# A change to a kernel

A Trainium2 kernel in raw Bass. Each change is traced through the code before it is run; then its result is given, and at the end why.

## The inputs

From the reference program:

~~~python
D_MODEL = 1024
BATCH = 1
SEQ = 1024
DEPTH = 1
GRID_W = 64
CTX_LEN = 256
EPS = 1e-6
MLA_HEADS = 4
MLA_Q_LORA = 256
MLA_KV_LORA = 128
MLA_NOPE = 128
MLA_ROPE = 64
MLA_V = 128
MLA_WIDTH = MLA_HEADS * MLA_V
ROPE_BASE = 10000.0
ATTN_BLOCK = 128
HG_HEADS = 4
HG_K = 128
HG_V = 64
HG_WIDTH = HG_HEADS * HG_V
HG_CHUNK = 64
FN_GROUPS = 4
FN_GROUP_DIM = 64
FN_WIDTH = FN_GROUPS * FN_GROUP_DIM
MIX_WIDTH = MLA_WIDTH + HG_WIDTH + FN_WIDTH
FFN_HIDDEN = -(-8 * D_MODEL // (3 * 256)) * 256
O_CQ = 0
O_CKV = O_CQ + MLA_Q_LORA
O_KR = O_CKV + MLA_KV_LORA
O_HQ = O_KR + MLA_ROPE
O_HFF = O_HQ + HG_HEADS * HG_K
O_HFB = O_HFF + HG_HEADS * HG_K
O_HI = O_HFB + HG_HEADS * HG_K
O_HG = O_HI + HG_WIDTH
O_FN = O_HG + HG_WIDTH
IN_WIDTH = O_FN + FN_WIDTH
HEAD_DIM = 64
MIX_WIDTH_2 = D_MODEL
ATTN_HEADS = 6
ATTN_KV_HEADS = 2
ATTN_GROUP = ATTN_HEADS // ATTN_KV_HEADS
ATTN_WIDTH = ATTN_HEADS * HEAD_DIM
ATTN_KV_WIDTH = ATTN_KV_HEADS * HEAD_DIM
WINDOW = 128
BLOCK_Q = 128
def setup_inputs(seed=0):
    out = dict(first_inputs(seed))
    for name, value in second_inputs(seed + 1).items():
        if name != "x":
            out[name + "_2"] = value
    return out
def setup_inputs(seed=0):
    import zlib
    import numpy as np
    out = dict(_drawn_inputs(seed))
    spreads = {}
    factors = {'ctx': 4.06,
     'norm1_g': 5.566,
     'norm2_g': 3.125,
     'q_norm_g': 8.0,
     'kv_norm_g': 8.0,
     'hg_norm_g': 8.0,
     'attn_q_norm_2': 6.173,
     'attn_k_norm_2': 5.729,
     'attn_sinks_2': 59.68,
     'rwkv_k_k_2': 73.348,
     'rwkv_ln_b_2': 33.71,
     'mem_norm_g_2': 6.994,
     'mem_q_norm_2': 8.0,
     'mem_k_norm_2': 8.0,
     'conv_b_2': 11.948,
     'rel_bias_2': 4.845,
     'rwkv_w2_2': 8.0,
     'rwkv_a2_2': 3.13,
     'rwkv_k_a_2': 4.911,
     'rwkv_ln_w_2': 6.316,
     'ffn_norm_g_2': 2.743}
    for name, (base, spread) in spreads.items():
        noise = np.random.default_rng([zlib.crc32(name.encode()), seed]).standard_normal(out[name].shape)
        drawn = base * np.exp(spread * noise) if base else spread * noise
        out[name] = __import__('jax').numpy.asarray(drawn.astype(out[name].dtype))
    for name, factor in factors.items():
        out[name] = (out[name] * factor).astype(out[name].dtype)
    return out
~~~

## The kernel

This version passes the check below. Parts that the changes do not touch are left out, as marked.

~~~python
import math
from contextlib import ExitStack
import concourse.bass as bass
from concourse import mybir
F32 = mybir.dt.float32
F32R = mybir.dt.float32r
COLS = 53184
U8 = mybir.dt.uint8
I32 = mybir.dt.int32
ALU = mybir.AluOpType
ACT = mybir.ActivationFunctionType
AX = mybir.AxisListType.X
# ... lines 13 to 15 left out
SLOT = 2048
# ... lines 17 to 19 left out
    at = 0
# ... lines 21 to 38 left out
        self.by = None
    def __call__(self, key=None):
# ... lines 41 to 47 left out
    def at(self, key):
        return self.sem, self.counts.get(key, 0) if self.plan.counting else self.counts[key]
# ... lines 50 to 54 left out
    def wait_ge(self, sem, count):
        if self.seen.get(id(sem), 0) < count:
            self.seen[id(sem)] = count
            self.eng.wait_ge(sem, count)
class Silent:
    def matmul(self, *a, **k):
        return self
# ... lines 62 to 80 left out
def emit(nc, D, ctx):
# ... lines 82 to 84 left out
    def rounded(at, n=1):
# ... lines 86 to 92 left out
    class Region:
        def __init__(self, at, end=COLS):
            self.at, self.end = at, end
        def take(self, n):
            a = self.at
            self.at += -(-n // 8) * 8
            assert self.at <= self.end, self.at
            return a
        def tile(self, n):
            return cols(self.take(n), n)
# ... lines 103 to 105 left out
    product = sig("product")
    a_evac, a_hi, a_sq, a_rstd, a_norm = sig("a_evac"), sig("a_hi"), sig("a_sq"), sig("a_rstd"), sig("a_norm")
    a_gate, a_exp, a_step = sig("a_gate"), sig("a_exp"), sig("a_step")
    v_evac, v_lo, v_norm, v_res = sig("v_evac"), sig("v_lo"), sig("v_norm"), sig("v_res")
    v_soft, v_gate, v_state, v_step = sig("v_soft"), sig("v_gate"), sig("v_state"), sig("v_step")
    evac = (a_evac, v_evac)
    ring_in = [sig(f"ring_in{i}", 16) for i in range(NSLOT)]
    tile_in = [sig(f"tile_in{i}", 16) for i in range(8)]
    tile_out = [[sig(f"tile_out{i}_{a}", 16) for a in (0, 512)] for i in range(8)]
    p_sum, p_mask, p_gate = sig("p_sum"), sig("p_mask"), sig("p_gate")
    c_in = sig("c_in", 16)
    const_in, bias_in, skew_out, table_in = sig("const_in", 16), sig("bias_in", 16), sig("skew_out", 16), sig("table_in", 16)
    out_done = sig("out_done", 16)
    of_pe = [product]
    of_act = [a_evac, a_hi, a_sq, a_rstd, a_norm, a_gate, a_exp, a_step]
    of_pool = [p_sum, p_mask, p_gate]
    of_dve = [v_evac, v_lo, v_norm, v_res, v_soft, v_gate, v_state, v_step]
    low = Region(0)
# ... lines 124 to 128 left out
    ring_at = low.take(SLOT * NSLOT)
    ring = [cols(ring_at + SLOT * i, SLOT) for i in range(NSLOT)]
    mod = low.tile(96)
    mix0 = low.take(8192)
    mix = cols(mix0, 8192)
    H = low.at
    FT = H + 8192
# ... lines 136 to 138 left out
    mlo = rounded(mix0, 8)
    mixt = [cols(mix0 + k * 1024, 1024) for k in range(8)]
    hhi = rounded(FT, 8)
# ... lines 142 to 150 left out
    def fetch(name, src):
        fetch_at[name] = len(fetches)
        fetches.append(src)
    for m in range(0, 16, 2):
        fetch(("mod", m), D["w_mod"][m // 2])
    for i in range(3):
        fetch(("wi", i), D["w_in"][i])
    fetch("uq", D["w_uq"])
    fetch("ukv", D["w_ukv"])
    for m in range(16, 48, 2):
        fetch(("mod", m), D["w_mod"][m // 2])
    fetch(("wi", 3), D["w_in"][3])
    fetch("hi", D["w_i"])
# ... lines 164 to 169 stand in the diff
        split_at[name] = len(split_of)
        split_of.append((fetch_at[of], c, n))
        if home is None:
            home = turn_of_home[0]
            turn_of_home[0] = 1 - home
        split_home[name] = home
        split_before[name] = in_home.get(home)
        in_home[home] = name
    def fetch_ffn(tag, w_out, w_gu, w_dn):
        for i in range(4):
            fetch(("wo", tag, i), w_out[i])
            for j in range(2):
                split(("wo", tag, 2 * i + j), ("wo", tag, i), 1024 * j,
                      home=("out", 2 * i + j) if 2 * i + j < 7 else turn_of_home[0])
        turn_of_home[0] = 1 - turn_of_home[0]
        for m in range(22):
            fetch(("gu", tag, m), w_gu[m])
            for j in range(2):
                split(("gu", tag, m, j), ("gu", tag, m), 1024 * j, home=("out", 0) if m == 1 and j == 0 else None)
        for part in range(3):
            for m in range(8):
                fetch(("dn", tag, part, m), w_dn[part][m])
                split(("dn", tag, part, m), ("dn", tag, part, m), 0, 1024 if part < 2 else 768,
                      home=("last", m) if part == 2 and tag == 1 and m not in (0, 5) else None)
    def fetch_pj(lo_, hi_):
        for i in range(lo_, hi_):
            fetch(("pj", i), D["w_in2"][i])
# ... lines 197 to 200 left out
    fetch("va", D["w_va"])
    split(("va",), "va", 0)
    fetch("mk", D["w_mk"])
    fetch("mv", D["w_mv"])
# ... lines 205 to 209 left out
    def slot(name, c=0, n=SLOT):
        return ring[fetch_at[name] % NSLOT][:, c:c + n]
    def landed(name):
        i = fetch_at[name]
        return ring_in[i % NSLOT].at(i)
    def releases(name, *by):
        freed_by[fetch_at[name]] = by
    bank_of = {}
    def bank(key, n=512):
        b = bank_of[key]
        return ps[:, b * 512:b * 512 + n]
    stage_end = {}
    r0 = Region(H + 16384)
    ohr, relb, bst = r0.tile(384), r0.tile(6), r0.tile(2304)
    WORK = H + 10240
    hc = cols(FT, 2048)
    hct = [hc[:, k * 256:(k + 1) * 256] for k in range(8)]
    r0 = Region(WORK)
# ... lines 228 to 232 left out
    cq, cosb, sinb = mix[:, 4096:6144], mix[:, 6144:7168], mix[:, 7168:8192]
    cqt = [cq[:, 0:1024], cq[:, 1024:2048]]
    r1 = Region(WORK)
# ... lines 236 to 243 left out
    Pb = [mix[:, 6144:7424], ckv]
    Tb = [rb, cq[:, 0:1280]]
    units = [(hh, qb) for hh in range(4) for qb in range(8)]
    r3 = Region(WORK)
    masks = r3.tile(14 * 32).bitcast(U8)
    wide_masks = mix[:, 4096:5888].bitcast(I32)
    it = r3.tile(2560)
    O = mix[:, 6144:8192]
    qs = [r3.tile(1024), r3.tile(1024)]
    zs_at = r3.at
    zs = [[r3.tile(TT) for d in range(2)] for _ in range(2)]
# ... lines 255 to 270 stand in the diff
    stage_at = r5.take(1024)
    stage = cols(stage_at, 1024)
    acts = [cols(a, 1024) for a in act_at]
    act_lo = [rounded(a)[0] for a in act_at]
    homes = {0: (wh[0], wl[0]), 1: (wh[1], wl[1])}
    for m in range(7):
        homes["out", m] = act_lo[8 + 2 * m], act_lo[9 + 2 * m]
    for n_, m in enumerate((1, 2, 3, 4, 6, 7)):
        homes["last", m] = act_lo[2 * n_], act_lo[2 * n_ + 1]
    r5 = Region(stage_at, COLS - 4096)
    sq_t = [r5.tile(512), r5.tile(512)]
    acc_t, rb_t = r5.tile(512), r5.tile(512)
    r5 = Region(act_at[12], act_at[16])
# ... lines 284 to 289 left out
    r6 = Region(FT, H2)
# ... lines 291 to 299 left out
    va_T = mix[:, 0:1024]
    r7 = Region(FT + 1536 + 8)
    Pb_7 = [r7.tile(1536), r7.tile(1536)]
    assert r7.at <= FT + 1536 + 8 + 2048 + 3072
# ... lines 304 to 308 left out
    r8 = Region(FT, H2)
# ... lines 310 to 318 left out
    r9 = Region(r8.at)
    r8 = Region(H, FT)
# ... lines 321 to 328 left out
    assert r9.at <= COLS - 4096
    r8 = Region(ring_at, ring_at + SLOT * NSLOT)
    halves = [[r8.tile(512) for _ in range(6)] for _ in range(2)]
    r8 = Region(COLS - 4096)
# ... lines 333 to 335 left out
    def blk(x, L):
        return x[:, 0:1024].rearrange("p (n two l) -> p n two l", two=2, l=L)
# ... lines 338 to 340 left out
    def parts_of(hh):
        return [(6 + 3 * hh + i, what, n_, a, n) for i, what in enumerate(PARTS)
                for n_, (a, n) in enumerate(TB if what == "q" else TTB)]
# ... lines 344 to 374 left out
    def stage_over(seq, *stage):
        for other in ("pe", "act", "dve"):
            if (other, *stage) in stage_end:
                seq.wait_ge(*stage_end[(other, *stage)])
    def tensor_program(pe):
        M = pe.eng
        freed = {}
        turn = {}
        def claim(key, b, *by):
            for s, k in freed.get(b, ()):
                pe.wait_ge(*s.at(k))
            freed[b] = by
            bank_of[key] = b
            return ps[:, b * 512:b * 512 + 512]
        def next_of(banks):
            banks = tuple(banks)
            turn[banks] = turn.get(banks, -1) + 1
            return banks[turn[banks] % len(banks)]
        ALL = range(8)
        def dot(o, pairs):
            for n, (lhs, rhs) in enumerate(pairs):
                ins = M.matmul(o, lhs, rhs, start=n == 0, stop=n == len(pairs) - 1)
            return ins
# ... lines 398 to 433 left out
        def mla_inputs():
            for tile, width, of in ((0, T, "cq"), (1, T, "cq"), (2, TT, "ckv"), (3, TT, "kr"), (4, T, "kr")):
                pe.wait_ge(*landed(("wi", tile // 2)))
# ... lines 437 to 455 left out
            pe.wait_ge(*landed("uq"))
# ... lines 457 to 467 left out
            pe.wait_ge(*landed("ukv"))
# ... lines 469 to 518 left out
        def hgrn():
            HK, H8, HP, HO = ((0, 1), (2, 3)), ((0, 1), (2, 3)), (4, 5), (6, 7)
            def block(hh, tile, what, n_, a, n):
                name = ("wi", tile // 2)
                pe.wait_ge(*landed(name))
# ... lines 524 to 526 left out
                dot(o[:, 0:n], [(w[:, k * 128:k * 128 + 128], hsrc(k, a, n)) for k in range(8)]).then_inc(*product(key))
                if tile % 2:
                    releases(name, (product, key))
            def feed():
                pe.wait_ge(*landed("hi"))
                w = slot("hi")
                for c in range(10):
                    key = ("hi", c)
                    o = claim(key, next_of(HP), (evac[c % 2], key))
                    dot(o[:, 0:256], [(hsrc(k, c * 128, 128), w[:, k * 256:k * 256 + 256]) for k in range(8)]
                        ).then_inc(*product(key))
                    yield
                releases("hi", (product, key))
# ... lines 540 to 550 left out
                for m in range(2):
                    name = ("wi", 9)
                    pe.wait_ge(*landed(name))
                    w = slot(name, 1024 * m, 1024)
                    for a in (0, 512):
                        key = ("hg", m, a)
                        o = claim(key, next_of(HP), (a_evac, key))
                        dot(o, [(w[:, k * 128:k * 128 + 128], hsrc(k, a, 512)) for k in range(8)]).then_inc(*product(key))
# ... lines 559 to 561 left out
                    if m == 1:
                        releases(name, (product, key))
                        continue
                    pe.wait_ge(*landed("fn"))
                    w = slot("fn")
                    for c in range(8):
                        key = ("fn", c)
                        o = claim(key, next_of(HP), (evac[c % 2], key))
                        dot(o[:, 0:256], [(hsrc(k, c * 128, 128), w[:, k * 256:k * 256 + 256]) for k in range(8)]
# ... lines 571 to 573 left out
                    releases("fn", (product, key))
            def direction(hh, d):
# ... lines 576 to 589 left out
                pe.wait_ge(*a_evac.at(("hin", hh, "q", 512)))
# ... lines 591 to 596 left out
                for n_, (a, n) in enumerate(TTB):
# ... lines 598 to 603 left out
                for n_, (a, n) in enumerate(TTB):
# ... lines 605 to 638 left out
            def heads(d):
                for _ in range(14 * d):
                    yield
                for hh in range(4):
                    yield from direction(hh, d)
            for part in parts_of(0)[:5]:
# ... lines 645 to 650 stand in the diff
                    key = ("ot", m, half)
                    o = claim(key, next_of(ALL), (v_evac, key))
                    for j in range(4):
                        c = half * 4 + j
# ... lines 655 to 692 stand in the diff
                            for k in range(2)]).then_inc(*product(key))
        def out_projection(tag):
            for a in (0, 512):
                for m in range(8):
                    name = ("wo", tag, m)
                    key = (*name, a)
                    pe.wait_ge(*v_lo.at(("w", name)))
                    o = claim(key, next_of(ALL), (v_res, key))
                    dot3(o, name, 8, hhi, mlo, a, 512,
                         (lambda k: (("mix", tag), (k, a))) if m == 0 else None).then_inc(*product(key))
# ... lines 703 to 706 left out
        def up_1():
            def block(m, half, a):
# ... lines 709 to 711 left out
                o = claim(key, next_of(ALL),
                          (v_gate, ("act", 1, m) if a else ("act0", m)) if half else (a_evac, key))
                dot3(o, name, 8, hhi, hlo, a, 512, low_h(1, a) if m == half == 0 else None).then_inc(*product(key))
# ... lines 715 to 724 left out
        def up_2():
# ... lines 726 to 734 left out
            def half_of(name, a, low=None):
                b = held[name]
                return dot3(ps[:, b * 512 + a:b * 512 + a + 512], name, 8, hhi, hlo, a, 512, low)
            first = []
            for n_ in range(3):
                first.append(begin(n_ // 2, n_ % 2))
# ... lines 741 to 751 left out
        def down(tag):
            def block(part, m, a):
# ... lines 754 to 757 left out
                o = claim(key, next_of(ALL), (v_res, key))
                dot3(o, name, nk, hhi, act_lo[8 * part:], a, 512,
# ... lines 760 to 774 left out
        def second_inputs():
            def block(name, a):
                pe.wait_ge(*v_lo.at(("w", name)))
                key = (*name, a)
                o = claim(key, next_of(ALL), (evac[a // 512], key))
# ... lines 780 to 784 left out
            def head_sums(tag, j, width):
                pe.wait_ge(*a_sq.at(tag))
                for a, n in split_blocks(width):
                    o = claim(("sum", tag, a), next_of(ALL), (a_rstd, ("ln", tag, a)))
# ... lines 789 to 802 left out
            for n_, a in enumerate((0, 512)):
# ... lines 804 to 809 left out
            pe.wait_ge(*landed("mk"))
# ... lines 811 to 819 left out
            pe.wait_ge(*landed("mv"))
# ... lines 821 to 900 left out
        def rwkv():
            BP, BF = (4, 5), (6, 7)
            def prepare(s):
# ... lines 904 to 906 left out
                if s == 0:
                    pe.wait_ge(*table_in.at("rst"))
# ... lines 909 to 943 left out
            def group(s, j):
# ... lines 945 to 975 left out
                for Lv in (2, 4, 8, 16, 32):
                    pe.wait_ge(*p_mask.at(("am", g_, Lv)))
                    if Lv > 2:
                        pe.wait_ge(*a_evac.at(("tt", g_, Lv // 2)))
# ... lines 980 to 1001 left out
                pe.wait_ge(*a_evac.at(("tt", g_, 32)))
                pe.wait_ge(*a_evac.at(("tok", s, 0)))
# ... lines 1004 to 1013 left out
                pe.wait_ge(*a_evac.at(("tok", s, 2)))
# ... lines 1015 to 1035 left out
            def finish(s):
# ... lines 1037 to 1073 left out
                pe.wait_ge(*a_evac.at(("ry", s)))
# ... lines 1075 to 1109 left out
    def scalar_program(act):
        A = act.eng
        def split(name):
            i, c, w_ = split_of[split_at[name]]
            act.wait_ge(*ring_in[i % NSLOT].at(i))
            if split_before[name] is not None:
                act.wait_ge(*product.at(last_use(split_before[name])))
            A.activation(homes[split_home[name]][0][:, 0:w_], ring[i % NSLOT][:, c:c + w_],
                         ACT.Copy).then_inc(*a_hi(("w", name)))
        def high(tag, k, x, hi):
            A.activation(hi, x, ACT.Copy).then_inc(*a_hi((tag, k)))
# ... lines 1121 to 1134 left out
        def half_squares(key, k, src, sq, acc, scale=1.0):
# ... lines 1136 to 1143 left out
        def copy(key, out, in_):
            act.wait_ge(*product.at(key))
            A.activation(out, in_, ACT.Copy).then_inc(*a_evac(key))
        def start_and_norm():
            act.wait_ge(*c_in.at("c"))
# ... lines 1149 to 1152 left out
            for k in range(8):
                act.wait_ge(*tile_in[k].at(("x", k)))
                squares("x", k, hxt[k], 1024, sq_0)
            tile_roots("x", 8, 1024, rx, 1.0 / 1024, eps)
            act.wait_ge(*table_in.at("ctx"))
# ... lines 1158 to 1167 left out
        def mla_inputs():
# ... lines 1169 to 1174 left out
            for m in range(2):
                act.wait_ge(*v_evac.at(("in", m, 512)))
                act.wait_ge(*a_evac.at(("in", m, 0)))
# ... lines 1178 to 1181 left out
            act.wait_ge(*a_evac.at(("in", 2, 1024)))
# ... lines 1183 to 1192 left out
        def attention():
            scale = 1.0 / math.sqrt(192)
            for u in range(34):
                if 1 <= u < 33:
                    w = u - 1
                    for n_, (a, n) in enumerate(TTB):
# ... lines 1199 to 1209 left out
                if u >= 2 and u % 2 == 0:
                    hh, qb = units[u - 2]
                    copy(("o", u - 2), mix[:, hh * 1024 + qb * 128:hh * 1024 + qb * 128 + 128], bank(("o", u - 2), 128))
        def hgrn():
            def block(hh, tile, what, n_, a, n):
                key = ("hin", hh, what, a)
                if evac_of(what, n_) is not a_evac:
# ... lines 1217 to 1219 left out
                if what == "q":
                    act.wait_ge(*product.at(key))
                    A.activation(qs[hh % 2][:, a:a + n], bank(key, n), ACT.Silu).then_inc(*a_evac(key))
                else:
                    copy(key, zs[hh % 2][what == "b"][:, a:a + n], bank(key, n))
            def feed():
# ... lines 1226 to 1240 left out
                for m in range(2):
                    for a in (0, 512):
# ... lines 1243 to 1245 left out
                        A.activation(zg[:, m * 1024 + a:m * 1024 + a + 512], bank(key), ACT.Silu).then_inc(*a_evac(key))
# ... lines 1247 to 1249 left out
                    if m == 1:
                        continue
                    for c in range(8):
                        if c % 2 == 0:
                            copy(("fn", c), fn[:, c * 256:c * 256 + 256], bank(("fn", c), 256))
                        yield
                        yield
            def direction(hh, d):
# ... lines 1258 to 1260 left out
                for n_, (a, n) in enumerate(TTB):
# ... lines 1262 to 1289 left out
                for n_, (a, n) in enumerate(TTB):
# ... lines 1291 to 1302 left out
                yield
            def heads(d):
                for _ in range(14 * d):
                    yield
                for hh in range(4):
                    yield from direction(hh, d)
# ... lines 1309 to 1323 stand in the diff
                                 scale=1.0 - 2 * j).then_inc(*a_evac(("dft", j, m)))
# ... lines 1325 to 1338 stand in the diff
            for a in (0, 512):
                key = ("tail", tag, a)
                if a:
                    act.wait_ge(*product.at(("sums", "tail", tag, 0)))
                for k in range(8):
                    act.wait_ge(*v_res.at(("wo", tag, k, a)))
# ... lines 1345 to 1350 left out
                for k in range(8):
                    act.wait_ge(*v_norm.at(("h", tag, k, a)))
                    act.wait_ge(*product.at(("wo", tag, 7, a)))
                    A.activation(hhi[k][:, a:a + 512], hxt[k][:, a:a + 512], ACT.Identity,
                                 bias=mcol(3, k) if shift else 0.0).then_inc(*a_hi((("h", tag), k, a)))
        def up_1():
            def gate(m, a):
                key = ("gu", 1, m, 0, a)
                act.wait_ge(*product.at(key))
                A.activation(acts[m][:, a:a + 512], bank(key), ACT.Silu).then_inc(*a_evac(key))
# ... lines 1361 to 1374 left out
        def up_2():
            for m in range(22):
                for half, x in ((0, stage), (1, acts[m])):
# ... lines 1378 to 1393 left out
                    A.activation(x, bank(name, 1024), ACT.Identity, bias=v("cb", mm),
                                 scale=v("cw", 88 + mm)).then_inc(*a_evac(name))
# ... lines 1396 to 1398 left out
        def act_high(tag, part, a):
            for k in range(8 if part < 2 else 6):
# ... lines 1401 to 1403 left out
                high(("act", tag, part), (k, a), acts[8 * part + k][:, a:a + 512], hhi[k][:, a:a + 512])
# ... lines 1405 to 1421 left out
        def fin_half(a):
# ... lines 1423 to 1437 left out
            for k in range(8):
                act.wait_ge(*v_norm.at(("h2", k, a)))
                high("h2", (k, a), hxt[k][:, a:a + 512], h2[k][:, a:a + 512])
        def second_inputs():
# ... lines 1442 to 1450 left out
            def head_tile(i, j, *before):
# ... lines 1452 to 1454 left out
                act.wait_ge(*a_evac.at(("pj", i, 0)))
# ... lines 1456 to 1468 left out
            act.wait_ge(*table_in.at("mem"))
# ... lines 1470 to 1482 left out
        def windows():
            for u in range(18):
                if 1 <= u < 17:
                    w = u - 1
                    n_ = len(key_blocks(w))
                    for g0 in range(0, n_, 4):
                        if (w + g0 // 4) % 2 == 0:
                            w_ = min(4, n_ - g0) * 128
                            if w > 1:
                                act.wait_ge(*product.at(("wo", w - 2)))
# ... lines 1493 to 1515 left out
        def raws(ns):
            for n_ in ns:
# ... lines 1518 to 1525 left out
                A.activation(raw[n_], bank(name, 1024), ACT.Copy, scale=omu[:, m:m + 1]).then_inc(*a_evac(name))
                yield
        def rwkv():
# ... lines 1529 to 1531 left out
            def prepare(s):
# ... lines 1533 to 1539 left out
                for i, dst, bcol in ((0, sg, v("w0", p)), (1, aa, v("a0", p))):
                    key = ("lo", s, i)
                    act.wait_ge(*product.at(key))
                    A.activation(dst, bank(key), ACT.Sigmoid, bias=bcol).then_inc(*a_evac(key))
                yield
                if s > 2:
                    act.wait_ge(*v_step.at(("mix", s - 3)))
# ... lines 1547 to 1596 left out
            def finish(s):
                for _ in range(8):
                    yield
                if s:
                    act.wait_ge(*v_step.at(("mix", s - 1)))
# ... lines 1602 to 1639 left out
    def vector_program(dve):
        V = dve.eng
        def split(name):
            n = split_at[name]
            i, c, w_ = split_of[n]
            hi, lo_ = homes[split_home[name]]
            dve.wait_ge(*a_hi.at(("w", name)))
            V.tensor_tensor(lo_[:, 0:w_], ring[i % NSLOT][:, c:c + w_], hi[:, 0:w_].bitcast(F32),
                            ALU.subtract).then_inc(*v_lo(("w", name)))
            if n + 1 == len(split_of) or split_of[n + 1][0] != i:
                freed_by[i] = ((v_lo, ("w", name)),)
        def low_part(tag, k, x, hi, lo_):
            dve.wait_ge(*a_hi.at((tag, k)))
            V.tensor_tensor(lo_, x, hi.bitcast(F32), ALU.subtract).then_inc(*v_lo((tag, k)))
        def copy(key, out, in_):
            dve.wait_ge(*product.at(key))
            V.tensor_copy(out, in_).then_inc(*v_evac(key))
# ... lines 1657 to 1660 left out
        def modulation(m, nc_):
            name = ("mod", m - m % 2)
            dve.wait_ge(*landed(name))
# ... lines 1664 to 1705 left out
        def mla_inputs():
# ... lines 1707 to 1709 left out
            dve.wait_ge(*table_in.at("rope"))
# ... lines 1711 to 1760 left out
        def hgrn():
            dve.wait_ge(*table_in.at("masks"))
# ... lines 1763 to 1769 left out
            def feed():
# ... lines 1771 to 1787 left out
                for c in range(8):
                    if c % 2:
                        copy(("fn", c), fn[:, c * 256:c * 256 + 256], bank(("fn", c), 256))
                    yield
                    yield
            def direction(hh, d):
# ... lines 1794 to 1842 left out
                dve.wait_ge(*a_evac.at(("hin", hh, "q", 512)))
                V.tensor_tensor(Qh[d], Qh[d], q, ALU.mult).then_inc(*v_gate(("qh", hh, d)))
                for n_, (a, n) in enumerate(TTB):
# ... lines 1846 to 1892 left out
            def heads(d):
                for _ in range(14 * d):
                    yield
                for hh in range(4):
                    yield from direction(hh, d)
# ... lines 1898 to 1910 stand in the diff
                    dve.wait_ge(*product.at(key))
                    dve.wait_ge(*a_evac.at(("hg", m, 512 * half)))
                    a = m * 1024 + half * 512
# ... lines 1914 to 1930 stand in the diff
            if gate is None:
                V.tensor_tensor(x, bank(key), x, ALU.add).then_inc(*v_res(key))
            else:
                V.scalar_tensor_tensor(x, bank(key), gate, x, ALU.mult, ALU.add).then_inc(*v_res(key))
        def low_h(tag, k, a, shift):
            x, hi = hxt[k][:, a:a + 512], hhi[k][:, a:a + 512].bitcast(F32)
# ... lines 1937 to 1942 left out
        def out_projection(tag, gate, gain, shift):
            def norm(a):
                for k in range(9):
                    if k < 8:
                        dve.wait_ge(*tile_out[k][a // 512].at(("save", tag, k, a)))
# ... lines 1948 to 1959 stand in the diff
                        split(("wo", tag, m + 1))
                    if a == 0 and m == 7:
                        split(("gu", tag, 0, 0))
                    if a == 0:
                        dve.wait_ge(*tile_in[m].at(("res", tag, m)))
                    residual(("wo", tag, m, a), m, a, gate(m))
# ... lines 1966 to 1970 left out
        def up_1():
            def gated(m, a):
                key = ("gu", 1, m, 1, a)
                dve.wait_ge(*product.at(key))
                dve.wait_ge(*a_evac.at(("gu", 1, m, 0, a)))
# ... lines 1976 to 1992 left out
        def up_2():
            for m in range(22):
                for half, x in ((0, stage), (1, acts[m])):
# ... lines 1996 to 2008 left out
                    dve.wait_ge(*a_evac.at(name))
# ... lines 2010 to 2017 left out
        def act_low(tag, part, a):
            for k in range(8 if part < 2 else 6):
                low_part(("act", tag, part), (k, a), acts[8 * part + k][:, a:a + 512], hhi[k][:, a:a + 512],
                         act_lo[8 * part + k][:, a:a + 512])
        def down(tag, gate):
            for part in range(3):
                act_low(tag, part, 512)
                for m in range(8):
# ... lines 2026 to 2029 left out
                    if part == 0:
                        dve.wait_ge(*tile_in[m].at(("act", tag, m)))
# ... lines 2032 to 2046 left out
        def fin_half(a):
# ... lines 2048 to 2052 left out
            for k in range(9):
# ... lines 2054 to 2056 left out
                if k:
                    low_part("h2", (k - 1, a), hxt[k - 1][:, a:a + 512], h2[k - 1][:, a:a + 512],
# ... lines 2059 to 2082 left out
        def windows():
# ... lines 2084 to 2086 left out
            for u in range(18):
                if 1 <= u < 17:
                    w = u - 1
                    n_ = len(key_blocks(w))
                    for g0 in range(0, n_, 4):
                        if (w + g0 // 4) % 2:
                            w_ = min(4, n_ - g0) * 128
                            if w > 1:
                                dve.wait_ge(*product.at(("wo", w - 2)))
# ... lines 2096 to 2136 left out
        def raws(ns):
            for n_ in ns:
# ... lines 2139 to 2148 left out
                dve.wait_ge(*a_evac.at(name))
# ... lines 2150 to 2152 left out
        def rwkv():
            def prepare(s):
# ... lines 2155 to 2171 left out
                dve.wait_ge(*a_evac.at(("lo", s, 1)))
                V.tensor_tensor(Bh, Ah, aa, ALU.mult).then_inc(*v_step())
                yield
                if s == 0:
                    dve.wait_ge(*table_in.at("rst"))
# ... lines 2177 to 2221 left out
            def group(s, j):
# ... lines 2223 to 2234 left out
                if s == 0:
                    dve.wait_ge(*table_in.at("rmask"))
# ... lines 2237 to 2280 left out
            def finish(s):
# ... lines 2282 to 2284 left out
                bonus = mix[:, 3072 + p * 1024 + 512 * hf:3072 + p * 1024 + 512 * hf + 512]
# ... lines 2286 to 2315 left out
                V.tensor_tensor(bonus, y_f, ggs[s % 3], ALU.mult).then_inc(*v_step(("mix", s)))
# ... lines 2317 to 2326 left out
        hgrn()
        stage_done(dve, ("dve", "hgrn", 0))
        readout_and_fourier()
        stage_done(dve, ("dve", "mixed", 1))
# ... lines 2331 to 2347 left out
    def gpsimd_program(pool):
        G = pool.eng
        G.dma_start(c_both, D["c"]).then_inc(*c_in("c"))
        G.dma_start(vec, D["vecs"]).then_inc(*const_in())
        G.dma_start(cols(NVEC8, 384), D["cst"]).then_inc(*const_in("cst"))
        G.dma_start(ohr[0:33, :], D["onehot"]).then_inc(*bias_in())
        G.dma_start(relb[0:33, :], D["relb"]).then_inc(*bias_in("relb"))
        for k in range(8):
            G.dma_start(hxt[k], D["xT"][128 * k:128 * k + 128, :]).then_inc(*tile_in[k](("x", k)))
        G.dma_start(hc.rearrange("p (k t) -> p k t", k=8),
                    D["ctxT"].rearrange("(k p) t -> p k t", p=128)).then_inc(*table_in("ctx"))
        pool.wait_ge(*evac[0].at(("skew", 4)))
        pool.wait_ge(*evac[1].at(("skew", 5)))
        G.dma_start(D["skew"].rearrange("h (q m) -> q h m", m=384),
                    bst.rearrange("p (h m) -> p h m", h=6)).then_inc(*skew_out(0))
        pool.wait_ge(*table_in.at("ctx"))
        G.dma_start(cosb, D["rope"][0]).then_inc(*table_in())
# ... lines 2365 to 2370 stand in the diff
            xs_, xq, r = level_at(x, bc, d, lv)
            if lv == 1:
                pool.wait_ge(*v_gate.at(("bk", hh, d)))
                pool.wait_ge(*product.at(("sc", hh, d, 0, 1)))
            elif lv == 2:
# ... lines 2376 to 2378 left out
            G.tensor_tensor(xs_, r, blk(kks[d], L)[:, :, fs, :], ALU.subtract)
            G.tensor_tensor(xq, blk(bc, L)[:, :, fq, :], r, ALU.subtract).then_inc(*p_gate(("xd", hh, d, lv)))
        def heads(d):
            for _ in range(14 * d):
                yield
            for hh in range(4):
                for t in range(28):
                    if t == 5:
                        distances(hh, d, 1)
                    elif t == 10:
                        distances(hh, d, 2)
                    elif t in (13, 15, 17):
# ... lines 2391 to 2401 stand in the diff
                if k > 1:
                    pool.wait_ge(*p_sum.at((*key, k - 1)))
                G.tensor_tensor(acc, acc, sq[k % 2], ALU.add).then_inc(*p_sum((*key, k)))
        def block(tag, x_from, saved, last_up):
            for k in range(8):
                G.dma_start(hxt[k], x_from[128 * k:128 * k + 128, :]).then_inc(*tile_in[k](("res", tag, k)))
            for a in (0, 512):
                for k in range(8):
                    pool.wait_ge(*v_res.at(("wo", tag, k, a)))
                    G.dma_start(saved[128 * k:128 * k + 128, a:a + 512],
# ... lines 2412 to 2414 left out
            for k in range(8):
                for a in (0, 512):
                    pool.wait_ge(*tile_out[k][a // 512].at(("save", tag, k, a)))
                G.dma_start(hxt[k], saved[128 * k:128 * k + 128, :]).then_inc(*tile_in[k](("act", tag, k)))
        stage_over(pool, "mixed", 1)
        block(1, D["xT"], D["x1"], ("gu", 1, 21, 1, 512))
        for a in (0, 512):
# ... lines 2422 to 2425 left out
            for k in range(8):
                pool.wait_ge(*v_norm.at(("fin", k, a)))
                G.dma_start(D["x2"][128 * k:128 * k + 128, a:a + 512],
                            hxt[k][:, a:a + 512]).then_inc(*tile_out[k][a // 512](("x2", k, a)))
        pool.wait_ge(*v_lo.at(("h2", (7, 512))))
        G.dma_start(bias.rearrange("p (h j) -> p h j", h=6),
                    D["skew"][:, 127:127 + 128 * 383].rearrange("h (q m) -> q h m", m=383)[:, :, 0:256]
                    ).then_inc(*bias_in())
        G.dma_start(sink, D["sink"]).then_inc(*bias_in("sink"))
        G.dma_start(memx.rearrange("p (k t) -> p k t", k=8),
                    D["memT"].rearrange("(k p) t -> p k t", p=128)).then_inc(*table_in("mem"))
        stage_over(pool, "windows", 0)
        G.dma_start(lw, D["lora"]).then_inc(*table_in())
        G.dma_start(rst64, D["rst64"][:, 0:512]).then_inc(*table_in("rst"))
        pool.wait_ge(*table_in.at("rst"))
        pool.wait_ge(*product.at(("pj", 16)))
        G.dma_start(rmask, D["rmask"]).then_inc(*table_in("rmask"))
        for s in STEPS:
            for Lv in (2, 4, 8, 16, 32):
                for j in range(2):
# ... lines 2446 to 2452 left out
                    G.tensor_tensor(th(AM), th(AT), bc4(M_UP[Lv]), ALU.mult).then_inc(*p_mask(("am", (s, j), Lv)))
        stage_over(pool, "rwkv", 0)
# ... lines 2455 to 2458 left out
        for i in range(4):
            pool.wait_ge(*v_res.at(("dn", 2, 2, 2 * i + 1, 512)))
            G.dma_start(D["out"][256 * i:256 * i + 256, :].rearrange("(k p) t -> p k t", p=128),
                        hx[:, 2048 * i:2048 * i + 2048].rearrange("p (k t) -> p k t", k=2)).then_inc(*out_done(i))
        pool.wait_ge(*out_done.at(3))
    def sync_program(sp):
        for i, src in enumerate(fetches):
# ... lines 2466 to 2475 left out
    signals = [*of_pe, *of_act, *of_dve, *of_pool, *ring_in, *tile_in, *[s for two in tile_out for s in two], c_in, const_in, bias_in, skew_out, table_in, out_done]
# ... lines 2477 to 2489 left out
    K, M = w.shape
# ... lines 2491 to 2495 left out
    K, M = w.shape
# ... lines 2497 to 2507 left out
    V = {
        "bmod": col(a["b_mod"][0]), "g1": col(a["norm1_g"][0]), "g2": col(a["norm2_g"][0]),
        "gq": col(a["q_norm_g"][0]), "gkv": col(a["kv_norm_g"][0]), "ghg": col(a["hg_norm_g"][0]),
        "gfin": col(a["final_norm_g"]),
        "one": np.ones((128, 1), f), "eps": np.full((128, 1), 1e-6, f), "geps": np.full((128, 1), 64e-5, f),
        "mixg": col(a["mix_norm_g_2"][0]), "memg": col(a["mem_norm_g_2"][0]),
# ... lines 2514 to 2618 left out
    D = {}
    for k, t in m.items():
        D[k] = nc.dram_tensor("in_" + k, list(t.shape), mybir.dt.from_np(t.dtype), kind="ExternalInput").ap()
    for k in ("x1", "x2", "x3"):
        D[k] = nc.dram_tensor(k, [1024, 1024], F32, kind="Internal").ap()
# ... lines 2624 to 2628 left out
~~~

## The check

Each version is built for the chip and then run in the instruction-level simulator with its race detector on. The run must end, and the outputs must be finite and agree with the reference within bounds. A version can fail by a data race, a semaphore race, a deadlock, NaN or inf, wrong values, a read of memory that it has not written, or a refusal by the build. The simulator fills memory that was never written with NaN and refuses most reads of bytes that still belong to an earlier tile.

## Change 1, to the kernel above

~~~diff
--- before.py
+++ after.py
@@ -164,6 +164,9 @@
     for i in range(4, 10):
         fetch(("wi", i), D["w_in"][i])
     fetch("fn", D["w_fn"])
+    for j in range(2):
+        for i in range(2):
+            fetch(("dft", j, i), D["dft"][j][:, SLOT * i:SLOT * i + SLOT])
     split_at, split_of, split_home, in_home, split_before = {}, [], {}, {}, {}
     turn_of_home = [0]
     def split(name, of, c, n=1024, home=None):
@@ -255,16 +258,13 @@
     t1s, gs, kks = [[r3.tile(TT), r3.tile(TT)] for _ in range(3)]
     Xs, Sc, Qh = [[r3.tile(1024), r3.tile(1024)] for _ in range(3)]
     fn = r3.tile(2048)
-    assert r3.at - 2048 >= WORK + 23328
+    fmat, wf = r3.tile(257), r3.tile(512)
     zg = cols(zs_at, 2048)
     St = [mix[:, 4096:4608], mix[:, 4608:5120]]
     tots = [small[:, 64:74], small[:, 74:84]]
     S0s = [small[:, 96:160], small[:, 160:224]]
     r4 = Region(WORK + 8192)
-    dft = [r4.tile(4096), r4.tile(4096)]
     Y, Z = r4.tile(4096), r4.tile(2048)
-    fmat, wf = r4.tile(257), r4.tile(512)
-    r4 = Region(WORK)
     sqo, ms = r4.tile(2048), r4.tile(32)
     r5 = Region(FT + 8192, COLS - 4096)
     act_at = [mix0 + k * 1024 for k in range(8)] + [r5.take(1024) for k in range(14)]
@@ -645,6 +645,34 @@
                 block(0, *part)
             together(heads(0), heads(1), feed())
         def readout_and_fourier():
+            pe.wait_ge(*c_in.at("wf"))
+            for c in range(1, 8, 2):
+                pe.wait_ge(*v_evac.at(("fn", c)))
+                pe.wait_ge(*a_evac.at(("fn", c - 1)))
+            for j in range(2):
+                two = []
+                for m in range(2):
+                    key = ("dft", j, m)
+                    two.append(claim(key, next_of(ALL), (a_evac, key)))
+                for i in range(2):
+                    pe.wait_ge(*landed(("dft", j, i)))
+                    w = slot(("dft", j, i))
+                    for m in range(2):
+                        for c in range(4 * i, 4 * i + 4):
+                            ins = M.matmul(two[m], fn[:, c * 256 + m * 128:c * 256 + m * 128 + 128],
+                                           w[:, c % 4 * 512:c % 4 * 512 + 512], start=c == 0, stop=c == 7)
+                        if i:
+                            ins.then_inc(*product(("dft", j, m)))
+                    if i == 0:
+                        ins.then_inc(*product(("half", j)))
+                    releases(("dft", j, i), (product, ("dft", j, 1) if i else ("half", j)))
+                if j:
+                    continue
+                for m in range(2):
+                    key = ("nyq", m)
+                    o = claim(key, next_of(ALL), (v_evac, key))
+                    dot(o[:, 0:1], [(fn[:, c * 256 + m * 128:c * 256 + m * 128 + 128], fmat[:, 256:257])
+                                    for c in range(8)]).then_inc(*product(key))
             pe.wait_ge(*v_state.at("on"))
             for m in range(2):
                 for half in range(2):
@@ -655,38 +683,22 @@
                         ins = M.transpose(o[:, j * 128:j * 128 + 128],
                                           O[:, c * 256 + m * 128:c * 256 + m * 128 + 128], IDN)
                     ins.then_inc(*product(key))
-            pe.wait_ge(*table_in.at("wf"))
-            for j in range(2):
-                pe.wait_ge(*tile_in[j].at(("dft", j)))
-                for m in range(2):
-                    key = ("dft", j, m)
-                    o = claim(key, next_of(ALL), (a_evac, key))
-                    dot(o, [(fn[:, c * 256 + m * 128:c * 256 + m * 128 + 128], dft[j][:, c * 512:c * 512 + 512])
-                            for c in range(8)]).then_inc(*product(key))
-                    if j == 0:
-                        key = ("nyq", m)
-                        o = claim(key, next_of(ALL), (v_evac, key))
-                        dot(o[:, 0:1], [(fn[:, c * 256 + m * 128:c * 256 + m * 128 + 128], fmat[:, 256:257])
-                                        for c in range(8)]).then_inc(*product(key))
-            for j in range(2):
-                for m in range(2):
+            for m in range(2):
+                for j in range(2):
                     pe.wait_ge(*v_evac.at(("dft", j, m)))
                     pe.wait_ge(*a_evac.at(("dft", j, m)))
-                    if j == 0:
-                        pe.wait_ge(*v_evac.at(("nyq", m)))
-                    else:
-                        pe.wait_ge(*v_step.at(("zero", m)))
-            for m in range(2):
-                for n_, a in enumerate((0, 512)):
+                pe.wait_ge(*v_evac.at(("nyq", m)))
+                pe.wait_ge(*v_step.at(("zero", m)))
+            for n_, a in enumerate((0, 512)):
+                for m in range(2):
                     key = ("fz", m, a)
                     o = claim(key, next_of(ALL), (evac[n_], key))
                     dot(o, [(fmat[:, 0:128], Y[:, m * 1024 + a:m * 1024 + a + 512]),
                             (fmat[:, 128:256], Y[:, (2 + m) * 1024 + a:(2 + m) * 1024 + a + 512])]).then_inc(*product(key))
-            for m in range(2):
-                for n_, a in enumerate((0, 512)):
+            for n_, a in enumerate((0, 512)):
+                for m in range(2):
                     pe.wait_ge(*evac[n_].at(("fz", m, a)))
-            for m in range(2):
-                for n_, a in enumerate((0, 512)):
+                for m in range(2):
                     key = ("fw", m, a)
                     o = claim(key, next_of(ALL), (evac[n_], key))
                     dot(o, [(wf[:, m * 256 + k * 128:m * 256 + k * 128 + 128], Z[:, k * 1024 + a:k * 1024 + a + 512])
@@ -1309,15 +1321,22 @@
             for part in parts_of(0)[:5]:
                 block(0, *part)
             together(heads(0), heads(1), feed())
+        def mixed(tag, k, a):
+            high(("mix", tag), (k, a), mixt[k][:, a:a + 512], hhi[k][:, a:a + 512])
         def readout_and_fourier():
             act.wait_ge(*v_state.at(("o", 3)))
             A.activation(sqo, O, ACT.Square).then_inc(*a_step("sqo"))
+            mixed(1, 0, 0)
+            mixed(1, 0, 512)
             act.wait_ge(*v_step.at("ms"))
             A.activation(ms, ms, ACT.Ln, bias=eps, scale=1.0 / 64).then_inc(*a_step())
             act.wait_ge(*a_step.last())
             A.activation(ms, ms, ACT.Exp, scale=-0.5).then_inc(*a_step("ms"))
             for j in range(2):
                 for m in range(2):
+                    if j + m:
+                        mixed(1, 2 * j + m, 0)
+                        mixed(1, 2 * j + m, 512)
                     y = Y[:, (2 * j + m) * 1024:(2 * j + m + 1) * 1024]
                     act.wait_ge(*v_evac.at(("dft", j, m)))
                     A.activation(y[:, 1023:512:-1], bank(("dft", j, m))[:, 1:512], ACT.Copy,
@@ -1325,14 +1344,27 @@
             for m in range(2):
                 copy(("fz", m, 0), Z[:, m * 1024:m * 1024 + 512], bank(("fz", m, 0)))
             for m in range(2):
+                for a in (0, 512):
+                    act.wait_ge(*v_evac.at(("ot", m, a // 512)))
+                    mixed(1, 4 + m, a)
+            split(("wo", 1, 0))
+            for m in range(2):
                 copy(("fw", m, 0), mix[:, 6144 + m * 1024:6144 + m * 1024 + 512], bank(("fw", m, 0)))
+            for m in range(2):
+                act.wait_ge(*a_evac.at(("fw", m, 0)))
+                mixed(1, 6 + m, 0)
+            split(("wo", 1, 1))
+            for m in range(2):
+                act.wait_ge(*v_evac.at(("fw", m, 512)))
+                mixed(1, 6 + m, 512)
         def out_projection(tag, shift):
-            split(("wo", tag, 0))
-            for a in (0, 512):
-                for k in range(8):
-                    high(("mix", tag), (k, a), mixt[k][:, a:a + 512], hhi[k][:, a:a + 512])
-                if a == 0:
-                    split(("wo", tag, 1))
+            if tag == 2:
+                split(("wo", 2, 0))
+                for a in (0, 512):
+                    for k in range(8):
+                        mixed(2, k, a)
+                    if a == 0:
+                        split(("wo", 2, 1))
             for m in range(2, 8):
                 split(("wo", tag, m))
             split(("gu", tag, 0, 0))
@@ -1898,13 +1930,29 @@
             for part in parts_of(0)[:5]:
                 block(0, *part)
             together(heads(0), heads(1), feed())
+        def mixed(tag, k, a):
+            low_part(("mix", tag), (k, a), mixt[k][:, a:a + 512], hhi[k][:, a:a + 512], mlo[k][:, a:a + 512])
         def readout_and_fourier():
             o3 = O.rearrange("p (n v) -> p n v", v=64)
             dve.wait_ge(*a_step.at("sqo"))
             V.tensor_reduce(ms, sqo.rearrange("p (n v) -> p n v", v=64), AX, ALU.add).then_inc(*v_step("ms"))
+            mixed(1, 0, 0)
+            mixed(1, 0, 512)
+            for m in range(2):
+                V.memset(Y[:, (2 + m) * 1024 + 512:(2 + m) * 1024 + 513], 0.0).then_inc(*v_step(("zero", m)))
             dve.wait_ge(*a_step.at("ms"))
             V.tensor_tensor(o3, o3, ms.rearrange("p (n v) -> p n v", v=1).to_broadcast([128, 32, 64]),
                             ALU.mult).then_inc(*v_state("on"))
+            for j in range(2):
+                for m in range(2):
+                    y = Y[:, (2 * j + m) * 1024:(2 * j + m + 1) * 1024]
+                    copy(("dft", j, m), y[:, 0:512], bank(("dft", j, m)))
+                    if (j, m) == (1, 0):
+                        for i in range(2):
+                            copy(("nyq", i), Y[:, i * 1024 + 512:i * 1024 + 513], bank(("nyq", i), 1))
+                    if j + m < 2:
+                        mixed(1, 2 * j + m + 1, 0)
+                        mixed(1, 2 * j + m + 1, 512)
             for m in range(2):
                 for half in range(2):
                     key = ("ot", m, half)
@@ -1914,17 +1962,18 @@
                     V.scalar_tensor_tensor(mix[:, 4096 + a:4096 + a + 512], bank(key), v("ghg", m), zg[:, a:a + 512],
                                            ALU.mult, ALU.mult).then_inc(*v_evac(key))
             for m in range(2):
-                V.memset(Y[:, (2 + m) * 1024 + 512:(2 + m) * 1024 + 513], 0.0).then_inc(*v_step(("zero", m)))
-            for j in range(2):
-                for m in range(2):
-                    y = Y[:, (2 * j + m) * 1024:(2 * j + m + 1) * 1024]
-                    copy(("dft", j, m), y[:, 0:512], bank(("dft", j, m)))
-                    if j == 0:
-                        copy(("nyq", m), y[:, 512:513], bank(("nyq", m), 1))
-            for m in range(2):
                 copy(("fz", m, 512), Z[:, m * 1024 + 512:m * 1024 + 1024], bank(("fz", m, 512)))
             for m in range(2):
+                mixed(1, 4 + m, 0)
+                mixed(1, 4 + m, 512)
+            split(("wo", 1, 0))
+            for m in range(2):
+                mixed(1, 6 + m, 0)
+            for m in range(2):
                 copy(("fw", m, 512), mix[:, 6144 + m * 1024 + 512:6144 + m * 1024 + 1024], bank(("fw", m, 512)))
+            split(("wo", 1, 1))
+            for m in range(2):
+                mixed(1, 6 + m, 512)
         def residual(key, m, a, gate):
             x = hxt[m][:, a:a + 512]
             dve.wait_ge(*product.at(key))
@@ -1948,12 +1997,13 @@
                         normed(("h", tag, k, a), hxt[k][:, a:a + 512], rb_t, gain(k), ("rs", "tail", tag, a))
                     if k:
                         low_h(tag, k - 1, a, shift)
-            split(("wo", tag, 0))
-            for a in (0, 512):
-                for k in range(8):
-                    low_part(("mix", tag), (k, a), mixt[k][:, a:a + 512], hhi[k][:, a:a + 512], mlo[k][:, a:a + 512])
-                if a == 0:
-                    split(("wo", tag, 1))
+            if tag == 2:
+                split(("wo", 2, 0))
+                for a in (0, 512):
+                    for k in range(8):
+                        mixed(2, k, a)
+                    if a == 0:
+                        split(("wo", 2, 1))
             for a in (0, 512):
                 for m in range(8):
                     if a == 0 and 0 < m < 7:
@@ -2365,6 +2415,8 @@
         G.dma_start(sinb, D["rope"][1]).then_inc(*table_in("rope"))
         stage_over(pool, "attention", 0)
         G.dma_start(wide_masks, D["hmask"]).then_inc(*table_in("masks"))
+        G.dma_start(fmat, D["fmat"]).then_inc(*c_in())
+        G.dma_start(wf, D["w_f"]).then_inc(*c_in("wf"))
         def distances(hh, d, lv):
             L, fs, fq = level_block(d, lv)
             bc, x = zs[hh % 2][d], (t1s, Xs)[lv % 2][d]
@@ -2391,11 +2443,6 @@
                         distances(hh, d, (t - 13) // 2 + 3)
                     yield
         together(heads(0), heads(1))
-        stage_over(pool, "hgrn", 0)
-        for j in range(2):
-            G.dma_start(dft[j], D["dft"][j]).then_inc(*tile_in[j](("dft", j)))
-        G.dma_start(fmat, D["fmat"]).then_inc(*table_in())
-        G.dma_start(wf, D["w_f"]).then_inc(*table_in("wf"))
         def add(key, k, sq, acc):
             if 0 < k < 7:
                 pool.wait_ge(*a_sq.at((*key, k)))
~~~

### Trace

1. Hunks in order.
 - Fetch list: four `("dft", j, i)` slices enter the ring between `"fn"` and `wo`.
 - Layout: `fmat` and `wf` move to the end of r3. The two `dft` tiles go. `sqo` and `ms` now follow Z. One assert goes.
 - PE: DFT and Nyquist products move ahead of the "on" wait, with new product keys `("half", j)`. The fz and fw loops are reordered.
 - ACT and DVE: `mixed` and two `wo` splits move into `readout_and_fourier`. The zero memset moves up. `out_projection` keeps them for tag 2 only.
 - Pool: fmat and wf are loaded after the masks on `c_in`. The `stage_over(pool, "hgrn", 0)` and the dft loads go.

2. Layout relative to WORK = H+10240, with TT=1280. masks 0–448, it –3008, qs –5056, zs –10176, t1s –12736, gs –15296, kks –17856, Xs/Sc/Qh –24000, fn –26048, fmat –26312, wf –26824. r4: Y 8192–12288, Z –14336, sqo –16384, ms –16416. That ends below fn at 24000, so the removed assert's purpose is kept. r3 ends at H+37064 and must be at most 53184. r5 already requires H+32768 ≤ 49088, so H ≤ 16320, while r3 now asks for H ≤ 16120. H depends on lines left out, so the total cannot be formed and no fault follows.

3. Ring. Slice i carries columns 2048i..2048i+2047. For c=5, i=1 the read is at 512 inside the slice, which is column 2560 = 5·512 of the whole. Are slots freed? `releases` gives `("half", j)` for i=0, incremented on the last matmul (m=1, c=3), and `("dft", j, 1)` for i=1, also the last. PE matmuls complete in program order per the Trainium skill's tensor engine page. Fetch order equals use order. Each slot is released after its last reader.

4. PSUM accumulation. `two[0]` and `two[1]` are both open across i=0 and i=1. Does the second `start` clear the first's bits? Each is a 512-column claim in its own bank, and the PSUM page limits a clear to the bank containing the output. c=0 has start, c=7 stop. No mixing occurs.

5. fmat and wf arrival. `c_in` rises to 16 for "c", then 32 and 48. PE waits for "wf" = 48, the full count of all three. Could the wait for 16 be met by the new loads? ACT waits for "c" in `start_and_norm`, and the new loads are issued only after `stage_over(pool, "attention", 0)`, so the first load has landed. fn is covered by v_evac for c=1,3,5,7 and a_evac for c=0,2,4,6.

6. New sqo at 14336–16384 lies on gs and kks, and ms on kks. Who reads those last? Pool reads kks in `distances` before `p_gate`. The levels feed head outputs, and ACT writes sqo only after `v_state.at(("o", 3))`. The O result depends on the products, the gates and the pool levels. The exact tail of `direction` is left out; the printed chain closes it.

7. Zero memset at 10752 and 11776, inside t1s. DVE has waited for `a_step "sqo"`, which ACT issues after its own hgrn, so ACT reads and the pool writes it consumed are over. Y copies write only 0:512, ACT writes 513..1023, and nyq writes column 512 of j=0. Column 512 of j=1 stays zero, and PE waits for `("zero", m)`.

8. `mixed` writes hhi. hhi[0..1] = FT..FT+2047, the old hct, whose readers precede the hgrn outputs. hhi[2] = 0–1024 and hhi[3] = 1024–2048 cover masks and `it`, finished as in step 6. hhi[6] = 4096–5120 and hhi[7] = 5120–6144 overlap zg (5056–7104). Does ACT overwrite zg before DVE reads it for `ot`? ACT first waits for `v_evac ("ot", m, a // 512)` for all four, which are the reads of zg. No overlap in time.

9. Homes. wo 0 takes 6144–8192. Its hi part touches zg up to 7104, after the same four ot waits. wo 1 takes 8192–10240, the first half of Y. ACT reaches that split after copying fw(0,0) and fw(1,0), whose products follow every fz matmul on the in-order PE; DVE's low half waits on a_hi. wo 2 takes the rest of Y. wo 3 takes Z (12288–14336), read by the fw a=512 matmuls; ACT waits for `v_evac ("fw", m, 512)` for m=0,1 before it. wo 4 covers sqo, already reduced. wo 5 covers ms, read by "on". The pair for wo 7 may cover fn or wf, but PE has then finished fw.

10. In-place lows. mlo[k] is mixt[k] itself. DVE waits for a_hi of the same (k, a), so ACT has read it. Tiles 6 and 7 at a=0: ACT waits for its own a_evac, then high, then DVE's low. At a=512, DVE copies fw, ACT waits for v_evac, then DVE waits for a_hi. O's readers, the transposes, precede fw on PE.

11. Cycle check by hand. ACT: sqo, high 0, waits "ms". DVE: reduce ms, low 0, memsets, waits ACT's ms, "on", copy dft(0,0). ACT: dft(0,0), high 1, dft(0,1) after its DVE copy, high 2, dft(1,0), high 3, dft(1,1). DVE: dft(0,0), low 1, dft(0,1), low 2, dft(1,0), nyq, low 3, dft(1,1). Low 1 needs high 1, which needs only dft(0,0); low 2 needs dft(0,1); low 3 needs dft(1,0). All precede it. For PE, the ten claims are dft, dft, nyq, nyq, dft, dft, then four ot. ot(1,0) reuses the bank of dft(0,0) and waits on its a_evac, available independently of ot. fz(0,0) reuses the nyq bank, evacuated before. Tail: DVE does fz 512, lows 4 and 5, split 0, lows 6 and 7 at a=0, which need ACT's fw a=0; PE's fw a=0 waits only for a_evac fz and the ot banks. DVE then copies fw 512, whose PE wait `v_evac ("fz", m, 512)` is met already. No cycle.

12. Keys. PE's `out_projection` waits on `v_lo ("w", ("wo",1,0))` and on the mix keys for m=0. All 16 mix keys are still produced for tag 1: k=0,1,2,3,4,5,6,7 at both a. Splits 0 and 1 appear once on both engines and precede 2..7 in the same order. The table_in and tile_in increments disappear together with their waits.

13. Pool without the hgrn stage wait: its next actions sit behind `stage_over(pool, "mixed", 1)`, so hxt reloads stay ordered. PE's DFT writes only claimed banks, whose readers `claim` waits for.

14. The riskiest new access is the wo 1 split over Y, closed by the fw products following all fz matmuls. The zg overlap is closed by the four ot waits. What remains open is the r3 space total and unseen tails. The forecast is a pass.

Verdict before the run: it passes the check (chance of passing: 79 in 100).

### Result

The version passed the check. It also gave the right result on a Trainium2 chip.

## Why change 1 passed

A near version failed with a semaphore race:

~~~text
SemaphoreRace: DVE (I-17445) waits for semaphore $151 table_in >= 64, which can be met by Pool (I-20937) (incremented it to 64) and also by Pool (I-20939) (incremented it to 96): on hardware the wait may pass after either.
~~~

From that version to this one:

~~~diff
--- before.py
+++ after.py
@@ -646,5 +646,5 @@
             together(heads(0), heads(1), feed())
         def readout_and_fourier():
-            pe.wait_ge(*table_in.at("wf"))
+            pe.wait_ge(*c_in.at("wf"))
             for c in range(1, 8, 2):
                 pe.wait_ge(*v_evac.at(("fn", c)))
@@ -2416,6 +2416,6 @@
         stage_over(pool, "attention", 0)
         G.dma_start(wide_masks, D["hmask"]).then_inc(*table_in("masks"))
-        G.dma_start(fmat, D["fmat"]).then_inc(*table_in())
-        G.dma_start(wf, D["w_f"]).then_inc(*table_in("wf"))
+        G.dma_start(fmat, D["fmat"]).then_inc(*c_in())
+        G.dma_start(wf, D["w_f"]).then_inc(*c_in("wf"))
         def distances(hh, d, lv):
             L, fs, fq = level_block(d, lv)
~~~

The place where this could most easily have broken is the semaphore that counts the two new loads. Pool issues `G.dma_start(wide_masks, D["hmask"]).then_inc(*table_in("masks"))` and then, with no wait between, the loads of `fmat` and `wf`. DVE's `hgrn` begins with `dve.wait_ge(*table_in.at("masks"))`.

In the near version the two loads also counted on `table_in`. The message says the DVE wait for `table_in >= 64` can be met by the Pool increment to 64 and also by the one to 96. Counting 16 per load, "ctx" and the two rope loads bring `table_in` to 48, the masks to 64, `fmat` to 80 and `wf` to 96, so the wait is the masks wait and the later increment is that of `wf`. The DMA page gives the rule: DMAs in flight together may finish in any order, and a shared semaphore can pass its count before the earlier one has landed.

Here the lines are `.then_inc(*c_in())` and `.then_inc(*c_in("wf"))`. On `c_in` the only earlier count is "c", at 16, which ACT awaits in `start_and_norm`; both loads follow `stage_over(pool, "attention", 0)`. PE waits for `c_in.at("wf")`, 48, the full total, so no partial count satisfies it. Nothing later shares the masks count until Pool passes further stage waits.

The trace in hindsight. Step 5 decided it for `c_in`: 16, 32, 48, with the PE wait at the full total. It did not name the masks load on `table_in`, issued just before, which is what the choice of `c_in` protects; step 12 only notes that `table_in` increments and waits go together.

Step 8 holds: `zs_at` is taken after both `qs` tiles, so `zg` starts at 448 + 2560 + 2048 = 5056 and ends at 7104. `hhi[6]` meets it in 64 columns and `hhi[7]` in all 1024, and the four "ot" waits order both.

Steps 2, 6 and 13 rested partly on left-out lines: the value of H, the tail of `direction`, and the stage waits. The pass settles those doubts for the simulator, and the chip gave the right result.

To carry over. When a change adds DMAs right behind another on the same queue, check whether they count on a semaphore that some engine awaits at an intermediate total; such a wait is safe if every later increment is ordered after the wait or after the increments that the wait counted.
